# A change to a kernel

A Trainium2 kernel in Tile for eight cores. Each change is traced through the code before it is run; then its result is given, and at the end why.

## The inputs

From the reference program:

~~~python
D_MODEL = 2048
BATCH = 1
SEQ = 256
DEPTH = 1
CTX_LEN = 256
GRID_W = 64
RW_HEAD = 64
RW_WIDTH = D_MODEL // 2
RW_HEADS = RW_WIDTH // RW_HEAD
DECAY_LORA = 64
AAA_LORA = 64
CONV_W = 3
GN_EPS = 64e-5
MLA_HEADS = 8
QK_NOPE = 128
QK_ROPE = 64
QK_DIM = QK_NOPE + QK_ROPE
V_HEAD = 128
MLA_WIDTH = MLA_HEADS * V_HEAD
Q_LORA = 512
KV_LORA = 256
ROPE_BASE = 10000.0
Q_BLOCK = 128
EPS = 1e-6
IN_WIDTHS = (3 * RW_WIDTH,
             RW_WIDTH,
             2 * DECAY_LORA,
             2 * AAA_LORA,
             Q_LORA,
             KV_LORA,
             QK_ROPE,
             MLA_WIDTH,
             2 * D_MODEL)
IN_WIDTH = sum(IN_WIDTHS)
kernel_name = "hybrid_rwkv7_mla_prefix_dit_block"
f32 = jnp.float32
_drawn_inputs = setup_float32
def setup_float32(seed: int = 0) -> dict:
    key = jax.random.key(0)
    ks = iter(jax.random.split(key, 32))
    nrm = lambda shape, s: jax.random.normal(next(ks), shape, f32) * s
    D = D_MODEL
    conv_centre = jnp.array([0.0, 1.0, 0.0], f32)[None, :, None]
    return {
        "x": nrm((BATCH, SEQ, D), 1.0),
        "c": nrm((BATCH, D), 1.0),
        "ctx": nrm((BATCH, CTX_LEN, D), 1.0),
        "c_ctx": nrm((D,), 1.0),
        "norm_w": 1.0 + nrm((DEPTH, D), 0.05),
        "w_mod": nrm((DEPTH, D, 3 * D), 0.5 * D ** -0.5),
        "b_mod": nrm((DEPTH, 3 * D), 0.01),
        "w_in": nrm((DEPTH, D, IN_WIDTH), D ** -0.5),
        "conv_rkv": conv_centre + nrm((DEPTH, CONV_W, 3 * RW_WIDTH), 0.2),
        "w0": jax.random.uniform(next(ks), (DEPTH, 2, RW_WIDTH), f32, -4.0, 1.0),
        "w_decay_up": nrm((DEPTH, 2, DECAY_LORA, RW_WIDTH), 0.1 * DECAY_LORA ** -0.5),
        "a0": nrm((DEPTH, 2, RW_WIDTH), 0.5),
        "w_a_up": nrm((DEPTH, 2, AAA_LORA, RW_WIDTH), 0.5 * AAA_LORA ** -0.5),
        "k_k": 0.85 + nrm((DEPTH, RW_WIDTH), 0.05),
        "k_a": 1.0 + nrm((DEPTH, RW_WIDTH), 0.05),
        "r_k": nrm((DEPTH, RW_HEADS, RW_HEAD), 0.1),
        "ln_x_w": 1.0 + nrm((DEPTH, RW_WIDTH), 0.05),
        "ln_x_b": nrm((DEPTH, RW_WIDTH), 0.01),
        "q_norm_w": 1.0 + nrm((DEPTH, Q_LORA), 0.05),
        "w_uq": nrm((DEPTH, Q_LORA, MLA_HEADS * QK_DIM), Q_LORA ** -0.5),
        "kv_norm_w": 1.0 + nrm((DEPTH, KV_LORA), 0.05),
        "w_ukv": nrm((DEPTH, KV_LORA, MLA_HEADS * (QK_NOPE + V_HEAD)), KV_LORA ** -0.5),
        "q_gain": 1.0 + nrm((DEPTH, QK_DIM), 0.05),
        "k_gain": 1.0 + nrm((DEPTH, QK_DIM), 0.05),
        "w_branch_rwkv": nrm((DEPTH, RW_WIDTH, D), RW_WIDTH ** -0.5),
        "w_branch_mla": nrm((DEPTH, MLA_WIDTH, D), MLA_WIDTH ** -0.5),
        "w_out": nrm((DEPTH, D, D), D ** -0.5),
    }
def setup_float32(seed=0):
    import zlib
    import numpy as np
    out = dict(_drawn_inputs(seed))
    spreads = {}
    factors = {'c_ctx': 2.721,
     'norm_w': 3.056,
     'b_mod': 6.903,
     'w_decay_up': 64.0,
     'k_k': 200.0,
     'k_a': 5.99,
     'ln_x_w': 189.801,
     'ln_x_b': 200.0,
     'q_norm_w': 33.243,
     'w_uq': 6.361,
     'kv_norm_w': 34.882,
     'q_gain': 34.015,
     'k_gain': 34.458}
    for name, (base, spread) in spreads.items():
        noise = np.random.default_rng([zlib.crc32(name.encode()), seed]).standard_normal(out[name].shape)
        drawn = base * np.exp(spread * noise) if base else spread * noise
        out[name] = __import__('jax').numpy.asarray(drawn.astype(out[name].dtype))
    for name, factor in factors.items():
        out[name] = (out[name] * factor).astype(out[name].dtype)
    return out
def setup_inputs():
    return {k: jnp.asarray(v).astype(jnp.bfloat16) for k, v in setup_float32(0).items()}
~~~

## The kernel

This version passes the check below. Parts that the changes do not touch are left out, as marked.

~~~python
import numpy as np
import ml_dtypes
import concourse.bass as bass
import concourse.tile as tile
from concourse import mybir
ALL = ("core_a", "core_b", "hbm")
DUMP = None
def input_shard_spec():
    return {
        "w0": (None, None, ALL),
        "w_decay_up": (None, None, None, ALL),
        "a0": (None, None, ALL),
# ... lines 13 to 37 left out
    bf = np.concatenate([c.astype(np.float32) for c in cols], 1).astype(ml_dtypes.bfloat16)
# ... lines 39 to 55 left out
def kernel(tc, ins, outs):
    nc = tc.nc
    bf = mybir.dt.bfloat16
# ... lines 59 to 61 left out
    OP = mybir.AluOpType
    V, A, G, T = nc.vector, nc.scalar, nc.gpsimd, nc.tensor
# ... lines 64 to 70 left out
    def rsqrt(pool, out, v, n, name, iters=2, eng=None):
# ... lines 72 to 91 left out
    def after(inst, other, sync=True):
# ... lines 93 to 102 left out
    pspool = tc.tile_pool(name="ps", bufs=1, space=bass.MemoryType.PSUM)
    ET = mybir.EngineType
    manual = tc.manual_schedule(engines={ET.PE, ET.DVE, ET.Activation})
    with cpool as cp, wpool as wp, mpool as mp, pspool as pp, manual:
        def ps(shape, dt=f32, tag="rw"):
            return pp.tile(shape, dt, tag=tag, bufs={"rw": 2, "rd": 2, "pj": 2, "ml": 2}[tag], name=tag)
# ... lines 109 to 112 left out
        A.dma_start(out=rowsA[0:16, :], in_=ins["c"][0].rearrange("(r f) -> r f", f=128))
        A.dma_start(out=rowsA[16:32, :], in_=ins["c_ctx"][:].rearrange("(r f) -> r f", f=128))
        cb = cp.tile([128, cb_np.shape[1]], bf, name="cb")
        cbt = nc.inline_tensor(cb_np, name="cbt")
        A.dma_start(out=cb[:], in_=cbt[:, :])
        cf = cp.tile([128, 128], f32, name="cf")
        A.dma_start(out=cf[:], in_=nc.inline_tensor(cf_np, name="cft")[:, :])
        identf = cf[:]
        ident, LE, LT, GE, GT, HB = [cb[:, i * 128:(i + 1) * 128] for i in range(6)]
        Ipk, I64, B2 = cb[:, 768:800], cb[:, 800:864], cb[:, 864:866]
# ... lines 123 to 145 left out
        G.dma_start(out=rowsN[9:25, :], in_=ins["norm_w"][0].rearrange("(r f) -> r f", f=128))
# ... lines 147 to 154 left out
        G.dma_start(out=rows8[2:6, :], in_=ins["q_norm_w"][0].rearrange("(r f) -> r f", f=128))
        G.dma_start(out=rows8[6:8, :], in_=ins["kv_norm_w"][0].rearrange("(r f) -> r f", f=128))
        G.dma_start(out=oneh[:], in_=cbt[0:8, bass.ds(pid, 1)])
# ... lines 158 to 165 left out
        DTb = cp.tile([128, 2, 8, 128], bf, name="DTb")
# ... lines 167 to 175 left out
        def wload(name, n, off, step, gate=None, tag=None, parts=2, free=0):
            t = wp.tile([128, 16, n], bf, name=name, tag=tag or name)
            m = 16 // parts
            for hf in range(parts):
                i = SP.dma_start(
                    out=t[:, m * hf:m * hf + m, :],
                    in_=w_in[:, m * hf:m * hf + m, bass.ds(pid * step + off, n)] if step
                    else w_in[:, m * hf:m * hf + m, off:off + n],
                )
                if gate is not None and hf >= free:
                    after(i, gate)
            return t
        pr = ps([128, 32], bf, "ml")
# ... lines 189 to 211 left out
            prb = ps([128, 256], f32, "ml")
# ... lines 213 to 221 left out
        def xtrans(b, gs=(0, 1)):
            for g in gs:
                pt = ps([128, 8, 128], bf, ("rw", "rd", "pj", "rw")[b])
                for k in range(8):
                    kt = 8 * g + k
# ... lines 227 to 239 left out
        pmod = ps([128, 4, 2], f32, "ml")
# ... lines 241 to 252 left out
            pwarm = ps([128, 512], f32, "ml")
# ... lines 254 to 268 left out
        prn = ps([128, 29], bf, "rd")
# ... lines 270 to 283 left out
        pr2 = ps([128, 7], bf, "ml")
        T.transpose(pr2[:], rowsB[:], cb[0:7, 0:7])
        psc = ps([128, 1], f32, "ml")
# ... lines 287 to 300 left out
        hT = mp.tile([128, 16, 512], bf, name="hT", tag="hT")
# ... lines 302 to 329 left out
        loA = mp.tile([128, 8, 512], bf, name="loA", tag="loA")
        pl = ps([128, 512], f32, "rw")
        puk = ps([128, 512], f32, "rd")
# ... lines 333 to 342 left out
        lp = late.__enter__()
        lastlo = V.tensor_scalar(lo[:, 256:512], pl[:, 256:512], scol[:], None, OP.mult)
        broadcast(loA[:, :, 256:512], lo[:, 256:512], "lorc")
# ... lines 346 to 351 left out
        after(G.memset(DTb[:], 0.0), lastlo)
# ... lines 353 to 361 left out
        A.copy(ub_k[:, 0, 2:258], puk[:, 0:256])
        A.activation(losq[:], pl[:], AF.Square)
        proj(puk, w_k, 1)
        plss = ps([128, 4], f32, "ml")
# ... lines 366 to 368 left out
        lssA = mp.tile([128, 8, 4], f32, name="lssA")
        lastls = V.tensor_copy(lss[:], plss[:])
        broadcast(lssA[:], lss[:], "lss")
        w_v = wload("w_v", 128, 2048, 128, lastlo)
        cm = cp.tile([128, 5, 2, 32], mybir.dt.uint8, name="cm")
        after(SP.dma_start(
            out=cm[:].rearrange("p a b c -> p (a b c)"), in_=nc.inline_tensor(cm_np, name="cmt")[:, :]
        ), lastls)
        wuq = wp.tile([128, 4, 192], bf, name="wuq")
# ... lines 378 to 385 stand in the diff
        rope = cp.tile([128, 2, 2, 64], f32, name="rope")
        after(SP.dma_start(
            out=rope[:].rearrange("p a b c -> p (a b c)"), in_=nc.inline_tensor(rope_np, name="ropet")[:, :]
        ), lastls)
        w_zr = wload("w_zr", 128, 3072, 128, lastls)
        gb = mp.tile([128, 256], bf, name="gb")
        after(SP.dma_start(out=gb[:], in_=bm[bass.ds(pid * 256 + 4096, 256)].partition_broadcast(128)), lastls)
        w_zm = wload("w_zm", 128, 5184, 128, lastls, tag="w_v")
        w_gm = wload("w_gm", 256, 8256, 256, lastls)
        w_gr = wload("w_gr", 256, 6208, 256, lastls)
        wbm = wp.tile([128, 8, 256], bf, name="wbm", tag="w_lo")
        after(SP.dma_start(out=wbm[:], in_=ins["w_branch_mla"][0].rearrange("(kt p) n -> p kt n", p=128)), lastls)
        wbr = wp.tile([128, 8, 256], bf, name="wbr", tag="w_k")
        after(SP.dma_start(out=wbr[:], in_=ins["w_branch_rwkv"][0].rearrange("(kt p) n -> p kt n", p=128)), lastls)
        wo = wp.tile([128, 16, 256], bf, name="wo")
        after(SP.dma_start(out=wo[:], in_=ins["w_out"][0].rearrange("(kt p) n -> p kt n", p=128)), lastls)
        wg = wp.tile([128, 16, 256], bf, name="wg")
        after(SP.dma_start(out=wg[:], in_=w_mod[:, :, bass.ds(pid * 256 + 4096, 256)]), lastls)
# ... lines 404 to 406 left out
        ), lastls)
# ... lines 408 to 411 left out
        G.tensor_scalar(kah[:, 1:2], ka_c, -0.5, 1.0, OP.mult, OP.add)
# ... lines 413 to 427 left out
        puv = ps([128, 512], f32, "pj")
        pws = []
        def warm2(n):
            pwarm = ps([128, 512], f32, "pj")
# ... lines 432 to 434 left out
            pw = ps([128, 2, 256], f32, "ml" if hb else "rw")
# ... lines 436 to 449 left out
        A.activation(twd[:, 0:256], loA[:, 0, 0:256], AF.Tanh)
        A.copy(ub_k[:, 1, 2:258], puk[:, 256:512])
        mk_pw(0)
        thas = [lp.tile([128, 512], bf, tag="tha", bufs=2, name="tha") for _ in range(2)]
        def mk_tha(c):
            cs = slice(256 * c, 256 * c + 256)
            pa = ps([128, 2, 256], f32, "rd")
            for d in range(2):
                T.matmul(pa[:, d, :], wau[:, d, :], loA[:, 1, cs], start=True, stop=True)
            for d in range(2):
                A.activation(thas[d][:, cs], pa[:, d, :], AF.Tanh, scale=0.5, bias=a0h[:, d:d + 1])
        pkf = conv(1, ub_k, 2, "rw")
        mk_tha(0)
        A.activation(ksq[:], pkf, AF.Square, scale=kk_c)
        mk_lw(0)
        V.tensor_scalar(kx[:], pkf, kk_c, None, OP.mult)
        A.activation(twd[:, 256:512], loA[:, 0, 256:512], AF.Tanh)
        warm2(2)
        pss = ps([128, 8], f32, "ml")
# ... lines 469 to 471 left out
        V.tensor_scalar(kss[:], pss[:], 1e-12, None, OP.add)
        rsqrt(mp, krs[:], kss[:], 8, "rk")
# ... lines 474 to 477 left out
        bet = lp.tile([128, 2, 512], bf, name="bet", tag="bet")
        KK = lp.tile([128, 2, 512], bf, name="KK", tag="KK")
        bh = lp.tile([128, 2, 512], bf, name="bh")
        Kh = lp.tile([128, 2, 512], bf, name="Kh")
        rho = lp.tile([128, 2, 256], bf, name="rho")
        kms = lp.tile([128, 2, 256], bf, name="kms")
# ... lines 484 to 489 stand in the diff
            pc = ps([128, 512], f32, ("rw", "rd", "ml")[i])
            for b in range(4):
                T.matmul(pc[:, b * 128:b * 128 + 128], lw[:, b, d, :], allm[d][i], start=True, stop=True)
            keep[d][0].append(pc)
        for d in range(2):
# ... lines 495 to 502 left out
            V.tensor_scalar(na[:], thas[d][:], -0.5, -0.5, OP.mult, OP.add)
# ... lines 504 to 507 left out
        pkb = ps([128, 512], f32, "ml")
# ... lines 509 to 513 left out
        V.tensor_tensor(kkn[:], kx[:], pkb[:], OP.mult)
        V.tensor_copy(kT[:], pkf)
        cum(1, 0)
# ... lines 517 to 522 stand in the diff
            A.activation(E1[:], pcs[0][:], AF.Exp)
            A.activation(E3[:], pcs[1][:], AF.Exp, scale=-1.0)
            V.tensor_tensor(bn[:], na[:], kkn[:], OP.mult)
            V.tensor_tensor(kap[:, d, :], kkn[:], E1[:], OP.mult)
            V.tensor_tensor(bet[:, d, :], bn[:], E3[:], OP.mult)
# ... lines 528 to 536 left out
        for d in range(2):
            pcs, E2, E4, bn, km, fm, E3 = keep[d][:7]
            G.tensor_scalar(fm[:], thas[d][:], kah[:, 0:1], kah[:, 1:2], OP.mult, OP.add)
            G.tensor_tensor(km[:], fm[:], kT[:], OP.mult)
            G.tensor_tensor(KK[:, d, :], km[:], E3[:], OP.mult)
        Rt = lp.tile([128, 2, 8, 128], bf, name="Rt", tag="Rt")
        bht = lp.tile([128, 8, 128], bf, name="bht", tag="thw", bufs=2)
        Kht = lp.tile([128, 8, 128], bf, name="Kht", tag="kap2")
        Vt = lp.tile([128, 4, 128], bf, name="Vt")
        NT = lp.tile([128, 2, 8, 128], bf, name="NT", tag="NT")
        AkT = lp.tile([128, 2, 8, 128], bf, name="AkT", tag="AkT")
        Bb = lp.tile([128, 2, 4, 128], bf, name="Bb", tag="lw")
        Bk = lp.tile([128, 2, 4, 128], bf, name="Bk", tag="thw", bufs=2)
        X = lp.tile([128, 2, 8, 32], bf, name="X")
        DT = lp.tile([128, 2, 8, 32], bf, name="DT")
        TR = lp.tile([128, 2, 8, 128], bf, name="TR")
        def tposes(src, tag="rw"):
# ... lines 554 to 558 left out
        def amat(dst, lhs, rhs, h, half, mask, tag, pool=False):
            pm = ps([128, 2, 2, 128], f32, tag)
# ... lines 561 to 581 left out
            px = ps([128, 8, 32], f32, "rd")
# ... lines 583 to 585 left out
        def st_dt(h):
            V.transpose(DT[:, h].rearrange("p s c -> p (s c)"), D[:, h].rearrange("p s c -> p (s c)"))
            for q in range(4):
                V.tensor_copy(
                    DTb[32 * q:32 * q + 32, h, :, 32 * q:32 * q + 32], DT[32 * q:32 * q + 32, h]
# ... lines 591 to 593 left out
        def st_px2(h):
            px = ps([128, 8, 32], f32, "rd")
            for s in range(8):
                T.matmul(px[:, s, :], DTb[:, h, s, :], X[:, h, s, :], start=True, stop=True)
            pxs[h] = px
        fills = []
        pur = ps([128, 512], f32, "pj")
        def f_r(part):
            return lambda: proj(pur, w_r, 0, range(4 * part, 4 * part + 4))
        def fill(n=1):
            for _ in range(n):
                if fills:
                    fills.pop(0)()
        def f_rt():
            ptk = tposes(kap)
            A.copy(Rt[:, :, :, 0:64], ptk[:].rearrange("p s (h c) -> p h s c", h=2))
        def f_vt():
            ptv = ps([128, 4, 128], bf, "rw")
            for b in range(4):
                T.transpose(ptv[:, b, :], vT[:, b * 128:b * 128 + 128], ident)
            A.copy(Vt[:], ptv[:])
        def f_ak(h, half):
            return lambda: amat(AkT, KK, kap, h, half, strict, "rw", True)
        def f_pak(h):
            def run():
                pak = ps([128, 8, 64], f32, "rw")
                for s in range(8):
                    T.matmul(
                        pak[:, s, :], AkT[:, h, s, :], Vt[:, s // 2, 64 * h:64 * h + 64], start=True, stop=True
# ... lines 623 to 672 stand in the diff
                for f in fs:
                    f()
            return run
        def evac_u(pu, ub, S):
            A.copy(ub[:, :, 2:258], pu.rearrange("p (s t) -> p s t", s=S))
        def f_vconv():
            st["pv"] = conv(2, ub_v, 2, "pj")
        def f_vT():
            A.copy(vT[:], st["pv"])
        def f_rc():
            evac_u(pur[:, 0:256], ub_r, 1)
        def f_rconv():
            st["pr"] = conv(0, ub_r, 1, "pj")
        def f_rT():
            A.copy(rT[:], st["pr"])
        Pd = [
            lp.tile([128, 8, 64], bf, tag="tha" if q < 2 else "na", bufs=2, name="Pd") for q in range(4)
        ]
        def mk_pd(E, q):
            return E.tensor_tensor(
                Pd[q][:], I64.unsqueeze(1).to_broadcast([128, 8, 64]),
# ... lines 694 to 702 left out
            def run():
                st_tp[name] = tposes(src, tag)
            return run
        def f_rt():
            ptk = tposes(kap)
            A.copy(Rt[:, :, :, 0:64], ptk[:].rearrange("p s (h c) -> p h s c", h=2))
        def f_bh(d):
            def run():
                V.tensor_tensor(bh[:, d, :], keep[d][3][:], keep[d][2][:], OP.mult)
            return run
        def f_bht():
            ptb = tposes(bh, "rw")
            A.copy(bht[:], ptb[:])
        def f_kht():
            ptK = tposes(Kh, "rw")
            A.copy(Kht[:], ptK[:])
        f_bh(0)()
        f_bh(1)()
        for h in range(2):
# ... lines 722 to 727 stand in the diff
        st_pred(0, 0)
        mk_pd(V, 0)
# ... lines 730 to 735 stand in the diff
                pm = ps([128, 2, 2, 128], f32, "rw")
                for b2 in range(2):
                    b = 2 * half + b2
                    for d in range(2):
                        T.matmul(
                            pm[:, b2, d, :], KK[64 * h:64 * h + 64, d, b * 128:b * 128 + 128],
                            kap[64 * h:64 * h + 64, d, b * 128:b * 128 + 128], start=True, stop=True,
                        )
                st["ak", h, half] = pm
            return run
        def ev_ak(h, half):
            def run():
                dv = AkT[:, h, 4 * half:4 * half + 4, :].rearrange("p (b d) c -> p b d c", d=2)
                mk = strict[:].unsqueeze(1).to_broadcast([128, 2, 2, 128])
                A.copy(dv, st["ak", h, half][:])
                pmask.append(G.tensor_tensor(dv, dv, mk, OP.mult))
            return run
        def pe_vt():
            st["vt"] = ps([128, 4, 128], bf, "rw")
            for b in range(4):
                T.transpose(st["vt"][:, b, :], vT[:, b * 128:b * 128 + 128], ident)
        def ev_vt():
            A.copy(Vt[:], st["vt"][:])
        def pe_pak(h):
            def run():
                st["pak"] = ps([128, 8, 64], f32, "rw")
                for s in range(8):
                    T.matmul(
                        st["pak"][:, s, :], AkT[:, h, s, :], Vt[:, s // 2, 64 * h:64 * h + 64],
                        start=True, stop=True,
                    )
            return run
        def ev_pak(h):
            return lambda: A.copy(Rt[:, h, :, 64:128], st["pak"][:])
        def pe_tp(name, src):
            def run():
                st[name] = tposes(src, "rw")
            return run
        def nop():
            pass
        slots = [
# ... lines 777 to 789 stand in the diff
            V.transpose(DT[:, h].rearrange("p s c -> p (s c)"), D[:, h].rearrange("p s c -> p (s c)"))
        def st_dtb(h):
            for q in range(4):
                V.tensor_copy(
                    DTb[32 * q:32 * q + 32, h, :, 32 * q:32 * q + 32], DT[32 * q:32 * q + 32, h]
# ... lines 795 to 813 left out
            sb[1]()
        st_dta(0)
        st_pred(1, 4)
# ... lines 817 to 824 stand in the diff
        prod = lp.tile([128, 256], bf, name="prod")
# ... lines 826 to 871 stand in the diff
        def f_qt():
            pq = ps([128, 4, 128], f32, "pj")
            for s in range(4):
                for h in range(2):
                    hh = slice(64 * h, 64 * h + 64)
                    T.matmul(pq[hh, s, :], TR[:, h, s, 0:64], Bb[:, h, s, :], start=True, stop=True)
            V.tensor_tensor(
                QT[:].rearrange("p (b d) t -> p b d t", d=2), pq[:].rearrange("p (b d) t -> p b d t", d=2),
                rho[:].rearrange("p d (b t) -> p b d t", t=128), OP.add,
            )
        py = []
        def f_intra(h):
            def run():
                py.append(ps([128, 256], f32, "rw"))
                hh = slice(64 * h, 64 * h + 64)
                for b in range(2):
                    for d in range(2):
                        s = 2 * b + d
                        o = py[h][hh, b * 128:b * 128 + 128]
                        T.matmul(o, Vt[:, b, hh], Bk[:, h, s, :], start=d == 0 and b == 0, stop=False)
                        T.matmul(o, TR[:, h, s, 64:128], Bb[:, h, s, :], start=False, stop=False)
            return run
        zs = {}
        def f_z(w, name, part):
            def run():
                if part == 0:
                    zs[name] = ps([128, 512], f32, "pj")
                proj(zs[name], w, 0, range(4 * part, 4 * part + 4))
                if part == 3:
                    pz = zs[name][:, 0:256]
                    th = lp.tile([128, 256], bf, name=name + "_th")
                    A.activation(th[:], pz, AF.Tanh, scale=0.5)
                    V.tensor_scalar(th[:], th[:], 0.5, 0.5, OP.mult, OP.add)
                    z = lp.tile([128, 256], bf, name=name + "_z")
                    V.tensor_tensor(z[:], th[:], pz, OP.mult)
                    zs[name] = z
# ... lines 908 to 910 left out
        def f_hc():
            pcf = ps([128, 256], f32, "pj")
            T.matmul(pcf[:], HB, prod[:], start=True, stop=True)
# ... lines 914 to 923 stand in the diff
        tmp = lp.tile([128, 2, 2, 64], f32, name="ropetmp", tag="E4", bufs=2)
        tm2 = lp.tile([128, 2, 2, 64], f32, name="ropetm2", tag="E4", bufs=2)
        qx = lp.tile([128, 2, 3, 128], bf, name="qx", tag="qraw")
        kx4 = lp.tile([128, 4, 4, 128], bf, name="kx4", tag="kvraw")
# ... lines 928 to 948 stand in the diff
        def f_qn():
            for b in range(2):
                V.scalar_tensor_tensor(
                    qn[:, b, :], qraw[:, b, :], rq[:, b:b + 1], gains[:, 0, :], OP.mult, OP.mult
                )
            for b in range(4):
                A.activation(vt2[:, b, :], kvraw[:, b, 128:256], AF.Copy, scale=rq[:, 2 + b:3 + b])
        def f_kn():
            for b in range(4):
                V.scalar_tensor_tensor(
                    kn[:, b, 0:128], kvraw[:, b, 0:128], rk2[:, 4 + b:5 + b], gains[:, 1, 0:128], OP.mult, OP.mult
                )
                V.scalar_tensor_tensor(
                    kn[:, b, 128:192], krr[:, b, :], rk2[:, b:b + 1], gains[:, 1, 128:192], OP.mult, OP.mult
                )
        def f_rope(i):
            src = (qn, kn)[i]
            def run():
                rot = src[:, 0:2, 128:192]
                rv = rot.rearrange("p b (a w f) -> p b a w f", a=2, w=2)
                tv = tmp[:, i].rearrange("p b (a w f) -> p b a w f", a=2, w=2)
                sv = rope[:, :, 1, :].rearrange("p b (a w f) -> p b a w f", a=2, w=2)
                for w in range(2):
                    G.tensor_tensor(tv[:, :, :, w, :], rv[:, :, :, 1 - w, :], sv[:, :, :, w, :], OP.mult)
                G.tensor_tensor(tm2[:, i], rot, rope[:, :, 0, :], OP.mult)
                G.tensor_tensor(rot, tm2[:, i], tmp[:, i], OP.add)
            return run
        def f_split(i):
            x4, src, n = ((qx, qn, 2), (kx4, kn, 4))[i]
            def run():
                if n == 4:
                    G.memset(kx4[:, :, 3, 64:128], 0.0)
                A.copy(x4[:, :, 0, :], src[:, :, 0:128])
                G.tensor_tensor(x4[:, :, 1, :], src[:, :, 0:128], x4[:, :, 0, :], OP.subtract)
                A.copy(x4[:, :, 2, 0:64], src[:, :, 128:192])
                lo_dst = x4[:, :, 2, 64:128] if n == 2 else x4[:, :, 3, 0:64]
                V.tensor_tensor(lo_dst, src[:, :, 128:192], x4[:, :, 2, 0:64], OP.subtract)
                if n == 4:
                    V.tensor_copy(kx4[:, :, 2, 64:128], kx4[:, :, 2, 0:64])
            return run
        def f_tq():
            ptq = ps([128, 6, 128], bf, "ml")
# ... lines 991 to 993 left out
        def f_tk(hb):
            def run():
                ptk4 = ps([128, 2, 4, 128], bf, "ml")
                for b2 in range(2):
                    for i in range(4):
                        T.transpose(ptk4[:, b2, i, :], kx4[:, 2 * hb + b2, i, :], ident)
                (A.copy if hb else V.tensor_copy)(
                    kT4[:].rearrange("p i b t -> p b i t")[:, 2 * hb:2 * hb + 2], ptk4[:]
                )
            return run
# ... lines 1004 to 1009 left out
                    att[b] = ps([128, 512], f32, "ml")
# ... lines 1011 to 1023 left out
            def run():
                P = lp.tile([128, 512], bf, tag="E3", bufs=2, name="P")
                sm = mp.tile([128, 1], f32, tag="sm", bufs=2, name="sm")
                A.activation(P[:], att[b][:], AF.Exp, bias=att["mx", b][:], scale=scale, accum_out=sm[:])
                V.reciprocal(sm[:], sm[:])
                V.tensor_scalar(P[:], P[:], sm[:], None, OP.mult)
                att["P", b] = P
            return run
        def f_pt(b):
            def run():
                ptp = ps([128, 4, 128], bf, "ml")
                for j in range(4):
                    T.transpose(ptp[:, j, :], att["P", b][:, j * 128:j * 128 + 128], ident)
                V.tensor_copy(PT[:, :, b * 128:b * 128 + 128], ptp[:])
# ... lines 1038 to 1040 left out
        def f_om():
            pom = ps([128, 256], f32, "ml")
            for j in range(4):
                T.matmul(pom[:], vt2[:, j, :], PT[:, j, :], start=j == 0, stop=j == 3)
            V.tensor_tensor(o_m[:], pom[:], zs["zm"][:], OP.mult)
            broadcast(omA[:], o_m[:], "oml")
        gates = lp.tile([128, 4, 256], bf, name="gates", tag="KK")
        pgs = {}
        def f_g(j, part):
            w = w_gr if j < 2 else w_gm
            def run():
                if part == 0:
                    pgs[j] = ps([128, 256], f32, "pj")
                for kt in range(4 * part, 4 * part + 4):
                    T.matmul(
                        pgs[j][:], w[:, kt, (j % 2) * 128:(j % 2) * 128 + 128], hT[:, kt, 0:256],
                        start=kt == 0, stop=kt == 15,
                    )
                if part == 3:
                    A.activation(gates[:, j, :], pgs[j][:], AF.Tanh, scale=0.5)
                    V.tensor_scalar(gates[:, j, :], gates[:, j, :], 0.5, 0.5, OP.mult, OP.add)
            return run
        gx = mp.tile([128, 256], f32, name="gx")
        def f_gx():
            pgm = ps([128, 256], f32, "pj")
            for kt in range(16):
                T.matmul(
# ... lines 1068 to 1090 stand in the diff
                    zs[name] = ps([128, 512], f32, "pj")
                proj(zs[name], w, 0, range(2 * part, 2 * part + 2))
                if part == 7:
                    pz = zs[name][:, 0:256]
                    th = lp.tile([128, 256], bf, name=name + "_th")
                    A.activation(th[:], pz, AF.Tanh, scale=0.5)
                    V.tensor_scalar(th[:], th[:], 0.5, 0.5, OP.mult, OP.add)
                    z = lp.tile([128, 256], bf, name=name + "_z")
                    V.tensor_tensor(z[:], th[:], pz, OP.mult)
                    zs[name] = z
            return run
        def f_gg(j, part):
            w = w_gr if j < 2 else w_gm
            def run():
                if part == 0:
                    pgs[j] = ps([128, 256], f32, "pj")
                for kt in range(2 * part, 2 * part + 2):
                    T.matmul(
                        pgs[j][:], w[:, kt, (j % 2) * 128:(j % 2) * 128 + 128], hT[:, kt, 0:256],
                        start=kt == 0, stop=kt == 15,
                    )
                if part == 7:
# ... lines 1113 to 1126 stand in the diff
        Z = lp.tile([128, 16, 2, 64], bf, name="Z", tag="Rt")
        orders = [
# ... lines 1129 to 1139 stand in the diff
                T.matmul(
                    py[h][64 * h:64 * h + 64, b * 128 + 32 * q:b * 128 + 32 * q + 32], zin(h, d, k),
                    QT[64 * h:64 * h + 64, 2 * b + d, 32 * q:32 * q + 32], start=False, stop=k == 15 and d == 1,
                )
        for k in range(1, 15):
# ... lines 1145 to 1157 stand in the diff
        inter(15, 0)
        inter(15, 1)
        fill(99)
        yb = lp.tile([128, 256], bf, name="yb")
        V.tensor_copy(yb[0:64, :], py[0][0:64, :])
        A.copy(yb[64:128, :], py[1][64:128, :])
        dump(yb[:], "y")
        pyc = ps([128, 256], f32, "rw")
        T.matmul(pyc[:], HC, yb[:], start=True, stop=True)
        ysq = lp.tile([128, 256], bf, name="ysq")
        A.activation(ysq[:], pyc[:], AF.Square)
        yc = lp.tile([128, 256], f32, name="yc", tag="E1", bufs=2)
        V.tensor_tensor(yc[:], pyc[:], Gc[:], OP.mult)
        pvr = ps([128, 4], f32, "rd")
# ... lines 1172 to 1178 left out
        pnb = ps([128, 256], f32, "rd")
# ... lines 1180 to 1186 left out
        V.tensor_tensor(o_r[:], yc[:], Hc[:], OP.add)
# ... lines 1188 to 1190 left out
        fill(99)
        mm = lp.tile([128, 2, 256], f32, name="mm", tag="bet")
        for j in range(2):
            pb = ps([128, 256], f32, "pj")
# ... lines 1195 to 1198 left out
        for b in range(2):
            ts = slice(128 * b, 128 * b + 128)
            mg = lp.tile([128, 2, 128], bf, name="mg", tag="kT" if b else "ksq")
            for j in range(2):
                pb = ps([128, 128], f32, "pj")
# ... lines 1204 to 1208 left out
            mgA = mp.tile([128, 8, 256], bf, name=f"mgA{b}", tag="hT" if b else "omA")
# ... lines 1210 to 1215 left out
            pf = ps([128, 256], f32, "rw")
# ... lines 1217 to 1225 left out
            finA = mp.tile([128, 8, 256], bf, name=f"finA{b}", tag="loA" if b else "orA")
# ... lines 1227 to 1231 left out
~~~

## The check

Each version is built for the chip and then run in the instruction-level simulator with its race detector on. The run must end, and the outputs must be finite and agree with the reference within bounds. A version can fail by a data race, a semaphore race, a deadlock, NaN or inf, wrong values, a read of memory that it has not written, or a refusal by the build. The simulator fills memory that was never written with NaN and refuses most reads of bytes that still belong to an earlier tile. Tile gives a tile its slot at its first write; tiles of one tag take their slots in the order in which the code first writes them, while other ready work may be reordered; a deadlock over slots is found when the kernel is built.

## Change 1, to the kernel above

~~~diff
--- before.py
+++ after.py
@@ -378,8 +378,8 @@
         wukv = wp.tile([128, 2, 256], bf, name="wukv")
         after(SP.dma_start(out=wuq[:], in_=ins["w_uq"][0].rearrange("(kt p) n -> p kt n", p=128)), lastls)
         after(SP.dma_start(out=wukv[:], in_=ins["w_ukv"][0].rearrange("(kt p) n -> p kt n", p=128)), lastls)
+        w_kr = wload("w_kr", 64, 5120, 0, lastls)
         w_r = wload("w_r", 128, 0, 128, lastls)
-        w_kr = wload("w_kr", 64, 5120, 0, lastls)
         gains = mp.tile([128, 2, 192], bf, name="gains")
         after(SP.dma_start(out=gains[:, 0, :], in_=ins["q_gain"][0].partition_broadcast(128)), lastls)
         after(SP.dma_start(out=gains[:, 1, :], in_=ins["k_gain"][0].partition_broadcast(128)), lastls)
@@ -484,6 +484,79 @@
         PC = lp.tile([128, 4, 4, 2], bf, name="PC")
         vT = lp.tile([128, 512], bf, name="vT")
         rT = lp.tile([128, 256], bf, name="rT")
+        lsum = mp.tile([128, 6], f32, name="lsum")
+        qraw = lp.tile([128, 2, 192], f32, name="qraw", tag="qraw")
+        kvraw = lp.tile([128, 4, 256], f32, name="kvraw", tag="kvraw")
+        krr = lp.tile([128, 4, 64], f32, name="krr")
+        scq = lp.tile([128, 192], bf, name="scq")
+        scr = lp.tile([128, 192], bf, name="scr")
+        sq = mp.tile([128, 10], f32, name="sq")
+        st = {}
+        def f_q(b):
+            def run():
+                if b == 0:
+                    st["q"] = ps([128, 2, 192], f32, "pj")
+                for i in range(4):
+                    T.matmul(
+                        st["q"][:, b, :], loA[:, 2 + i, b * 128:b * 128 + 128], wuq[:, i, :],
+                        start=i == 0, stop=i == 3,
+                    )
+                if b == 1:
+                    A.copy(qraw[:], st["q"][:])
+            return run
+        def f_kv(b):
+            def run():
+                if b % 2 == 0:
+                    st["kv"] = ps([128, 2, 256], f32, "pj")
+                for i in range(2):
+                    T.matmul(
+                        st["kv"][:, b % 2, :], loA[:, 6 + i, b * 128:b * 128 + 128],
+                        wukv[:, i, :], start=i == 0, stop=i == 1,
+                    )
+                if b % 2:
+                    A.copy(kvraw[:, b - 1:b + 1, :], st["kv"][:])
+            return run
+        def f_kr(b):
+            def run():
+                if b == 0:
+                    st["kr"] = ps([128, 4, 64], f32, "ml")
+                for kt in range(16):
+                    T.matmul(
+                        st["kr"][:, b, :], hT[:, kt, b * 128:b * 128 + 128], w_kr[:, kt, :],
+                        start=kt == 0, stop=kt == 15,
+                    )
+                if b == 3:
+                    A.copy(krr[:], st["kr"][:])
+            return run
+        vq = mp.tile([128, 6], f32, name="vq")
+        rq = mp.tile([128, 6], f32, name="rq")
+        vk = mp.tile([128, 4], f32, name="vk")
+        rk2 = mp.tile([128, 8], f32, name="rk2")
+        def f_lsum():
+            V.reduce_sum(
+                lsum[:, 0:2], lssA[:, 2:6, 0:2].rearrange("p r b -> p b r"), axis=mybir.AxisListType.X
+            )
+            V.tensor_tensor(lsum[:, 2:6], lssA[:, 6, :], lssA[:, 7, :], OP.add)
+        def f_sqa(*idx):
+            def run():
+                for i in idx:
+                    if i < 2:
+                        A.activation(scr[:], qraw[:, i, :], AF.Square, accum_out=sq[:, i:i + 1])
+                    elif i < 6:
+                        A.activation(scr[:, 0:128], kvraw[:, i - 2, 0:128], AF.Square, accum_out=sq[:, i:i + 1])
+                    else:
+                        A.activation(scr[:, 0:64], krr[:, i - 6, :], AF.Square, accum_out=sq[:, i:i + 1])
+            return run
+        def f_rq():
+            V.tensor_scalar(vq[:, 0:2], lsum[:, 0:2], 1e-6 / 512, 1e-12, OP.mult, OP.add)
+            V.scalar_tensor_tensor(vq[:, 0:2], sq[:, 0:2], 1.0 / 192, vq[:, 0:2], OP.mult, OP.add)
+            V.tensor_scalar(vq[:, 2:6], lsum[:, 2:6], 1.0 / 256, 1e-6, OP.mult, OP.add)
+            rsqrt(mp, rq[:], vq[:], 6, "rq", eng=G)
+        def f_vk():
+            G.tensor_tensor(vk[:], rq[:, 2:6], rq[:, 2:6], OP.mult)
+            G.tensor_tensor(vk[:], vk[:], sq[:, 2:6], OP.mult)
+            G.tensor_tensor(vk[:], vk[:], sq[:, 6:10], OP.add)
+            G.tensor_scalar(vk[:], vk[:], 1.0 / 192, 1e-6, OP.mult, OP.add)
         keep = []
         allm = ((LT, LE, GT), (GT, GE, LT))
         def cum(d, i):
@@ -517,6 +590,8 @@
         cum(1, 1)
         cum(0, 2)
         cum(1, 2)
+        f_q(0)()
+        f_q(1)()
         proj(puv, w_v, 0, range(6, 16))
         for d in range(2):
             pcs, E2, E4, bn, km, fm, E3, E1, na = keep[d]
@@ -623,50 +698,6 @@
                     )
                 A.copy(Rt[:, h, :, 64:128], pak[:])
             return run
-        lsum = mp.tile([128, 6], f32, name="lsum")
-        qraw = lp.tile([128, 2, 192], f32, name="qraw", tag="qraw")
-        kvraw = lp.tile([128, 4, 256], f32, name="kvraw", tag="kvraw")
-        krr = lp.tile([128, 4, 64], f32, name="krr")
-        scq = lp.tile([128, 192], bf, name="scq")
-        scr = lp.tile([128, 192], bf, name="scr")
-        sq = mp.tile([128, 10], f32, name="sq")
-        st = {}
-        def f_q(b):
-            def run():
-                if b == 0:
-                    st["q"] = ps([128, 2, 192], f32, "ml")
-                for i in range(4):
-                    T.matmul(
-                        st["q"][:, b, :], loA[:, 2 + i, b * 128:b * 128 + 128], wuq[:, i, :],
-                        start=i == 0, stop=i == 3,
-                    )
-                if b == 1:
-                    A.copy(qraw[:], st["q"][:])
-            return run
-        def f_kv(b):
-            def run():
-                if b % 2 == 0:
-                    st["kv"] = ps([128, 2, 256], f32, "ml")
-                for i in range(2):
-                    T.matmul(
-                        st["kv"][:, b % 2, :], loA[:, 6 + i, b * 128:b * 128 + 128],
-                        wukv[:, i, :], start=i == 0, stop=i == 1,
-                    )
-                if b % 2:
-                    A.copy(kvraw[:, b - 1:b + 1, :], st["kv"][:])
-            return run
-        def f_kr(b):
-            def run():
-                if b == 0:
-                    st["kr"] = ps([128, 4, 64], f32, "ml")
-                for kt in range(16):
-                    T.matmul(
-                        st["kr"][:, b, :], hT[:, kt, b * 128:b * 128 + 128], w_kr[:, kt, :],
-                        start=kt == 0, stop=kt == 15,
-                    )
-                if b == 3:
-                    A.copy(krr[:], st["kr"][:])
-            return run
         pmask = []
         def f_seq(*fs):
             def run():
@@ -722,6 +753,9 @@
             amat(NT, bet, kap, h, 0, strict, "ml" if h else "rw")
             amat(NT, bet, kap, h, 1, strict, "ml" if h else "rw")
         f_rt()
+        f_kv(0)()
+        f_kv(1)()
+        f_sqa(0, 1)()
         proj(puv, w_v, 1, range(0, 5))
         st_px1(0, 0)
         proj(puv, w_v, 1, range(5, 14))
@@ -730,6 +764,10 @@
         st_px1(1, 0)
         proj(puv, w_v, 1, range(14, 16))
         evac_u(puv[:], ub_v, 2)
+        f_lsum()
+        f_kv(2)()
+        f_kv(3)()
+        f_rq()
         st_pred(1, 0)
         def pe_ak(h, half):
             def run():
@@ -777,13 +815,12 @@
             (f_seq(pe_ak(0, 0), pe_ak(0, 1)), f_seq(ev_ak(0, 0), ev_ak(0, 1))),
             (f_vconv, f_vT),
             (f_seq(pe_ak(1, 0), pe_ak(1, 1)), f_seq(ev_ak(1, 0), ev_ak(1, 1))),
-            (f_seq(f_r(0), pe_vt), ev_vt),
-            (f_r(1), nop),
-            (f_seq(f_r(2), pe_tp("bht", bh)), lambda: A.copy(bht[:], st["bht"][:])),
-            (f_seq(f_r(3), pe_pak(0)), f_seq(ev_pak(0), f_rc)),
+            (f_seq(pe_vt, f_kr(0)), ev_vt),
+            (f_kr(1), nop),
+            (pe_tp("bht", bh), lambda: A.copy(bht[:], st["bht"][:])),
+            (f_seq(pe_pak(0), f_kr(2)), ev_pak(0)),
             (f_seq(pe_pak(1), pe_tp("kht", Kh)), f_seq(ev_pak(1), lambda: A.copy(Kht[:], st["kht"][:]))),
         ]
-        fills += [f_rconv, f_seq(f_rT, f_q(0), f_q(1)), f_kv(0), f_kv(1), f_kv(2), f_kv(3)]
         def st_x(h):
             A.copy(X[:, h], pxs[h][:])
         def st_dta(h):
@@ -817,8 +854,58 @@
         st_dtb(0)
         st_dta(1)
         st_dtb(1)
-        fill()
-        fill()
+        f_kr(3)()
+        f_sqa(2, 3, 4, 5)()
+        f_r(0)()
+        for h in range(2):
+            for half in range(2):
+                ptr = ps([128, 4, 128], f32, "rd" if h else "rw")
+                for s4 in range(4):
+                    s = 4 * half + s4
+                    T.matmul(ptr[:, s4, :], DTb[:, h, s, :], Rt[:, h, s, :], start=True, stop=True)
+                (V.tensor_copy if half == 0 else A.copy)(TR[:, h, 4 * half:4 * half + 4, :], ptr[:])
+        f_r(1)()
+        f_r(2)()
+        f_r(3)()
+        f_rc()
+        Mt = lp.tile([128, 4, 8, 64], bf, name="Mt", tag="NT")
+        Bh = lp.tile([128, 4, 8, 64], bf, name="Bh", tag="AkT")
+        def pe_m(q, half, tag):
+            pm = ps([128, 4, 64], f32, tag)
+            r = slice(32 * q, 32 * q + 32)
+            for h in range(2):
+                hh = slice(64 * h, 64 * h + 64)
+                for s4 in range(4):
+                    s = 4 * half + s4
+                    T.matmul(
+                        pm[hh, s4, :], TR[r, h, s, 0:64], bht[r, s, hh], start=True, stop=True,
+                        tile_position=(32 * q, 64 * h),
+                    )
+            V.tensor_tensor(
+                Mt[:, q, 4 * half:4 * half + 4], pm[:], Pd[q][:, 4 * half:4 * half + 4], OP.add
+            )
+        def pe_b(q, half, tag):
+            pb = ps([128, 4, 64], f32, tag)
+            r = slice(32 * q, 32 * q + 32)
+            for h in range(2):
+                hh = slice(64 * h, 64 * h + 64)
+                for s4 in range(4):
+                    s = 4 * half + s4
+                    T.matmul(
+                        pb[hh, s4, :], Kht[r, s, hh], Vt[r, s // 2, hh], start=True, stop=False,
+                        tile_position=(32 * q, 64 * h),
+                    )
+                    T.matmul(
+                        pb[hh, s4, :], bht[r, s, hh], TR[r, h, s, 64:128], start=False, stop=True,
+                        tile_position=(32 * q, 64 * h),
+                    )
+            A.copy(Bh[:, q, 4 * half:4 * half + 4], pb[:])
+        for q, tag in ((0, "rd"), (3, "rd"), (1, "pj"), (2, "rw")):
+            pe_b(q, 1, tag)
+        for q, tag in ((1, "ml"), (2, "ml"), (0, "rw"), (3, "rd")):
+            pe_m(q, 1, tag)
+        f_rconv()
+        f_rT()
         for d in range(2):
             G.tensor_tensor(rho[:, d, :], rT[:], keep[d][1][:], OP.mult)
         rkt = lp.tile([128, 256], bf, name="rkt")
@@ -826,46 +913,6 @@
         G.tensor_tensor(kms[:, 0, :], keep[0][4][:, 0:256], keep[1][4][:, 0:256], OP.add)
         G.tensor_scalar(rkt[:], rT[:], rk_c, None, OP.mult)
         G.tensor_tensor(prod[:], rkt[:], kms[:, 0, :], OP.mult)
-        for h in range(2):
-            for half in range(2):
-                ptr = ps([128, 4, 128], f32, "rd" if h else "rw")
-                for s4 in range(4):
-                    s = 4 * half + s4
-                    T.matmul(ptr[:, s4, :], DTb[:, h, s, :], Rt[:, h, s, :], start=True, stop=True)
-                (V.tensor_copy if half == 0 else A.copy)(TR[:, h, 4 * half:4 * half + 4, :], ptr[:])
-        Mt = lp.tile([128, 4, 8, 64], bf, name="Mt", tag="NT")
-        Bh = lp.tile([128, 4, 8, 64], bf, name="Bh", tag="AkT")
-        pms, pbs = {}, {}
-        for q, tag in ((1, "rw"), (2, "rw"), (0, "ml"), (3, "ml")):
-            pms[q] = ps([128, 8, 64], f32, tag)
-            r = slice(32 * q, 32 * q + 32)
-            for h in range(2):
-                hh = slice(64 * h, 64 * h + 64)
-                for s in range(8):
-                    T.matmul(
-                        pms[q][hh, s, :], TR[r, h, s, 0:64], bht[r, s, hh], start=True, stop=True,
-                        tile_position=(32 * q, 64 * h),
-                    )
-            V.tensor_tensor(Mt[:, q, 4:8], pms[q][:, 4:8], Pd[q][:, 4:8], OP.add)
-        for q, tag in ((0, "rd"), (3, "rd"), (1, "pj"), (2, "pj")):
-            pbs[q] = ps([128, 8, 64], f32, tag)
-            r = slice(32 * q, 32 * q + 32)
-            for h in range(2):
-                hh = slice(64 * h, 64 * h + 64)
-                for s in range(8):
-                    T.matmul(
-                        pbs[q][hh, s, :], Kht[r, s, hh], Vt[r, s // 2, hh], start=True, stop=False,
-                        tile_position=(32 * q, 64 * h),
-                    )
-                    T.matmul(
-                        pbs[q][hh, s, :], bht[r, s, hh], TR[r, h, s, 64:128], start=False, stop=True,
-                        tile_position=(32 * q, 64 * h),
-                    )
-            A.copy(Bh[:, q, 4:8], pbs[q][:, 4:8])
-        for q in (1, 2, 0, 3):
-            V.tensor_tensor(Mt[:, q, 0:4], pms[q][:, 0:4], Pd[q][:, 0:4], OP.add)
-        for q in (0, 3, 1, 2):
-            A.copy(Bh[:, q, 0:4], pbs[q][:, 0:4])
         QT = lp.tile([128, 4, 128], bf, name="QT", tag="twd")
         def f_b(dst, lhs, h):
             return lambda: amat(dst, lhs, rho, h, 0, incl, "pj")
@@ -914,10 +961,6 @@
             V.tensor_tensor(Hc[:], pcf[:], vT[:, 0:256], OP.mult)
             V.scalar_tensor_tensor(Hc[:], Hc[:], lnb_c, zs["zr"][:], OP.add, OP.mult)
             V.tensor_scalar(Gc[:], zs["zr"][:], lnw_c, None, OP.mult)
-        vq = mp.tile([128, 6], f32, name="vq")
-        rq = mp.tile([128, 6], f32, name="rq")
-        vk = mp.tile([128, 4], f32, name="vk")
-        rk2 = mp.tile([128, 8], f32, name="rk2")
         qn = lp.tile([128, 2, 192], f32, name="qn")
         kn = lp.tile([128, 4, 192], f32, name="kn")
         vt2 = lp.tile([128, 4, 128], bf, name="vt2")
@@ -928,21 +971,6 @@
         qT4 = lp.tile([128, 2, 3, 128], bf, name="qT4")
         kT4 = lp.tile([128, 4, 4, 128], bf, name="kT4")
         PT = lp.tile([128, 4, 256], bf, name="PT")
-        def f_sq():
-            for b in range(2):
-                A.activation(scr[:], qraw[:, b, :], AF.Square, accum_out=sq[:, b:b + 1])
-            for b in range(4):
-                A.activation(scr[:, 0:128], kvraw[:, b, 0:128], AF.Square, accum_out=sq[:, 2 + b:3 + b])
-                A.activation(scr[:, 0:64], krr[:, b, :], AF.Square, accum_out=sq[:, 6 + b:7 + b])
-        def f_rq():
-            V.tensor_scalar(vq[:, 0:2], lsum[:, 0:2], 1e-6 / 512, 1e-12, OP.mult, OP.add)
-            V.scalar_tensor_tensor(vq[:, 0:2], sq[:, 0:2], 1.0 / 192, vq[:, 0:2], OP.mult, OP.add)
-            V.tensor_scalar(vq[:, 2:6], lsum[:, 2:6], 1.0 / 256, 1e-6, OP.mult, OP.add)
-            rsqrt(mp, rq[:], vq[:], 6, "rq", eng=G)
-            G.tensor_tensor(vk[:], rq[:, 2:6], rq[:, 2:6], OP.mult)
-            G.tensor_tensor(vk[:], vk[:], sq[:, 2:6], OP.mult)
-            G.tensor_tensor(vk[:], vk[:], sq[:, 6:10], OP.add)
-            G.tensor_scalar(vk[:], vk[:], 1.0 / 192, 1e-6, OP.mult, OP.add)
         def f_rk():
             rsqrt(mp, rk2[:, 0:4], vk[:], 4, "rk2", eng=G)
             G.tensor_tensor(rk2[:, 4:8], rk2[:, 0:4], rq[:, 2:6], OP.mult)
@@ -1068,23 +1096,8 @@
                     pgm[:], sc[:, kt, 0:1].to_broadcast([128, 128]), wg[:, kt, :], start=kt == 0, stop=kt == 15
                 )
             V.tensor_tensor(gx[:], pgm[:], gb[:], OP.add)
-        def f_lsum():
-            V.reduce_sum(
-                lsum[:, 0:2], lssA[:, 2:6, 0:2].rearrange("p r b -> p b r"), axis=mybir.AxisListType.X
-            )
-            V.tensor_tensor(lsum[:, 2:6], lssA[:, 6, :], lssA[:, 7, :], OP.add)
         def f_bp(dst, lhs, h):
             return lambda: amat(dst, lhs, rho, h, 0, incl, "pj", True)
-        def f_sqa(*idx):
-            def run():
-                for i in idx:
-                    if i < 2:
-                        A.activation(scr[:], qraw[:, i, :], AF.Square, accum_out=sq[:, i:i + 1])
-                    elif i < 6:
-                        A.activation(scr[:, 0:128], kvraw[:, i - 2, 0:128], AF.Square, accum_out=sq[:, i:i + 1])
-                    else:
-                        A.activation(scr[:, 0:64], krr[:, i - 6, :], AF.Square, accum_out=sq[:, i:i + 1])
-            return run
         def f_zz(w, name, part):
             def run():
                 if part == 0:
@@ -1113,14 +1126,18 @@
                     A.activation(gates[:, j, :], pgs[j][:], AF.Tanh, scale=0.5)
                     V.tensor_scalar(gates[:, j, :], gates[:, j, :], 0.5, 0.5, OP.mult, OP.add)
             return run
-        fill(99)
-        fills += [f_seq(f_b(Bb, bet, 0), f_lsum), f_seq(f_kr(0), f_sqa(0)), f_seq(f_b(Bb, bet, 1), f_sqa(1)), f_kr(1),
-                  f_seq(f_bp(Bk, KK, 0), f_sqa(2)), f_kr(2), f_seq(f_bp(Bk, KK, 1), f_sqa(3)), f_kr(3), f_qt, f_sqa(4, 5),
-                  f_intra(0), f_seq(f_intra(1), f_sqa(6, 7)), f_sqa(8, 9), f_rq]
-        fills += [f_zz(w_zr, "zr", i) for i in range(8)] + [f_rk, f_hc, f_qn]
-        fills += [f_zz(w_zm, "zm", i) for i in range(2)] + [f_kn, f_rope(0), f_rope(1)]
-        fills += [f_zz(w_zm, "zm", i) for i in range(2, 8)] + [f_split(0), f_split(1)]
-        fills += [f_gg(2, i) for i in range(8)] + [f_tq, f_tk(0), f_tk(1)]
+        def f_mx(q, tag):
+            return lambda: pe_m(q, 0, tag)
+        def f_bx(q, tag):
+            return lambda: pe_b(q, 0, tag)
+        fills += [f_seq(f_mx(1, "ml"), f_sqa(6, 7)), f_seq(f_mx(2, "ml"), f_sqa(8, 9)), f_bx(0, "pj"), f_bx(3, "pj"),
+                  f_seq(f_b(Bb, bet, 0), f_vk), f_b(Bb, bet, 1), f_seq(f_bp(Bk, KK, 0), f_rk), f_bp(Bk, KK, 1),
+                  f_mx(0, "ml"), f_bx(1, "ml"), f_mx(3, "ml"), f_bx(2, "ml"),
+                  f_qt, f_seq(f_intra(0), f_intra(1), f_qn), f_kn]
+        fills += [f_zz(w_zr, "zr", i) for i in range(4)] + [f_rope(0), f_rope(1)]
+        fills += [f_zz(w_zr, "zr", i) for i in range(4, 8)] + [f_hc, f_split(0), f_split(1)]
+        fills += [f_zz(w_zm, "zm", i) for i in range(8)]
+        fills += [f_tq, f_tk(0), f_tk(1)] + [f_gg(2, i) for i in range(8)]
         fills += [f_sc(0, 0), f_sc(0, 1), f_sc(0, 2), f_sm(0), f_sc(1, 0), f_sc(1, 1), f_sc(1, 2), f_sm(1)]
         fills += [f_gg(3, i) for i in range(8)] + [f_pt(0), f_pt(1), f_om]
         fills += [f_gg(j, i) for j in (0, 1) for i in range(8)]
@@ -1129,11 +1146,18 @@
             [(b, q) for b in (2, 3, 0, 1) for q in range(4)],
             [(b, q) for b in (3, 2, 1, 0) for q in (3, 2, 1, 0)],
         ]
+        Bf = Bh[:].rearrange("p q s c -> p (q s) c")
+        def bidx(d, k):
+            b, q = orders[d][k]
+            return 8 * q + 2 * b + d
+        def slot(d, k):
+            if k <= 1:
+                return d
+            return int(bidx(d, k - 1) > bidx(1 - d, k - 1))
         def zin(h, d, k):
             if k == 1:
-                b, q = orders[d][0]
-                return Bh[64 * h:64 * h + 64, q, 2 * b + d, :]
-            return Z[64 * h:64 * h + 64, k, d, :]
+                return Bf[64 * h:64 * h + 64, bidx(d, 0), :]
+            return Z[64 * h:64 * h + 64, k, slot(d, k), :]
         def inter(k, h):
             for d in range(2):
                 b, q = orders[d][k]
@@ -1145,13 +1169,21 @@
             for h in range(2):
                 hh = slice(64 * h, 64 * h + 64)
                 pz = ps([128, 2, 64], f32, "rd")
-                for d in range(2):
+                ii = sorted(bidx(d, k) for d in range(2))
+                bsl = Bf[hh, ii[0]:ii[1] + 1:ii[1] - ii[0], :]
+                if h == 1:
+                    for e in range(2):
+                        T.matmul(pz[hh, e, :], I64[hh, :], Bf[hh, ii[e], :], start=e == 0, stop=False)
+                for e in range(2):
+                    d = [d for d in range(2) if slot(d, k + 1) == e][0]
                     b, q = orders[d][k]
-                    T.matmul(pz[hh, d, :], I64[hh, :], Bh[hh, q, 2 * b + d, :], start=d == 0, stop=False)
-                for d in range(2):
-                    b, q = orders[d][k]
-                    T.matmul(pz[hh, d, :], Mt[hh, q, 2 * b + d, :], zin(h, d, k), start=False, stop=d == 1)
-                (V.tensor_copy if h == 0 else A.copy)(Z[hh, k + 1], pz[hh])
+                    T.matmul(
+                        pz[hh, e, :], Mt[hh, q, 2 * b + d, :], zin(h, d, k), start=h == 0 and e == 0, stop=e == 1
+                    )
+                if h == 0:
+                    V.tensor_tensor(Z[hh, k + 1], pz[hh], bsl, OP.add)
+                else:
+                    A.copy(Z[hh, k + 1], pz[hh])
                 if k >= 8:
                     inter(k, h)
                 fill()
~~~

### Trace

1. Hunks in order.
- `w_kr` now loads ahead of `w_r` on the SP queue.
- The q/kv/kr helpers, `lsum`, `sq`, `vq`, `rq`, `vk`, `rk2`, `f_sqa`, `f_rq` and new `f_vk` move up. `st["q"]` and `st["kv"]` change PSUM tag from "ml" to "pj".
- `f_q(0)`, `f_q(1)` run after the `cum` calls. `f_kv`, `f_sqa(0, 1)`, `f_lsum`, `f_rq` run among the `puv` projections.
- Slots: `f_r` leaves, `f_kr(0..2)` enters. The early `fills` entry goes.
- `f_kr(3)`, `f_sqa(2..5)`, `f_r(0..3)`, `f_rc`, `f_rconv`, `f_rT` become direct calls around the TR loop.
- `Mt`/`Bh` are built per half by `pe_m`/`pe_b` with [128,4,64] PSUM tiles, half 1 at once and half 0 in `fills`.
- The fill list is reordered.
- The recurrence gets `Bf`, `bidx`, `slot`. For h=0 the Bh addition moves from an identity matmul to `V.tensor_tensor`.

2. SP order. Could PE wait for a weight queued behind a slot that PE itself must free? `w_zm` uses tag "w_v" and so waits for the last `proj(puv, w_v, ...)`. The weights needed before that point are `wuq` and `wukv`. They, `w_kr` and `w_r` are all written above `w_zm`, gated only by `lastls`. No cycle.

3. Tag "pj", two banks. From `warm2(2)` on, first writes run: the warm tile, `puv`, `q`, `kv`(0,1), `kv`(2,3), the conv of `f_vconv`, `pur`, `pe_b(1,1)`, conv of r, then fills. While `puv` is live, `q` takes the other bank and is freed by `A.copy(qraw[:], st["q"][:])`. `kv`(0,1) follows and is freed by its copy. `evac_u(puv[:], ub_v, 2)` precedes `f_kv(2)`. `pur = ps(...)` is named early, but its slot comes at the write in `f_r(0)`; `f_rc()` drains it before `f_rconv()`. Never more than two are live.

4. Tag "ml". `st["kr"]` stays open from `f_kr(0)` in the slots to `f_kr(3)`. The printed code writes no other "ml" tile in that span: vt, bht, pak and kht use "rw", px "rd", conv "pj". Lines 795 to 813 are not shown; one bank remains free beside kr in any case. Each `f_kr(b)` completes its 16 steps before the next `start`. A `first_mm` matmul clears bits and not data, as the Trainium skill's PSUM page states, so finished columns survive.

5. Does each moved read have its writer first? `f_sqa(0, 1)` follows the copy to `qraw`. `f_lsum` and then `f_rq` read `lssA` and `sq[:, 0:2]`, both written earlier. `sq[:, 2:6]` comes from `f_sqa(2, 3, 4, 5)` after `f_kv(3)`. `sq[:, 6:10]` comes from fills 1 and 2, and `f_vk` is in fill 5. `f_rk` is in fill 7, `f_qn` in 14, `f_kn` in 15, the ropes and splits later. `qx` shares "qraw" and `kx4` shares "kvraw": `f_split` is placed after `f_qn` and `f_kn`, the last readers. Names are defined before their calls; `f_seq`, absent from the moved block, is used only below its own definition.

6. Buffers reused by tag. `Mt` takes "NT" and `Bh` takes "AkT"; AkT's last shown reader is `pe_pak(1)` in the last slot, before `pe_b`. `Z` takes "Rt" (2048 elements in both), whose last reader is the TR loop. A new overlap: `Bk` (fill 7) is first written while `bht` is still needed by fills 9 to 12, and both use tag "thw". With `bufs=2`, `bht` holds one slot and the other belonged to a temporary whose writer lies in unseen lines; the printed decay stage that feeds `cum` has finished by then. The lines shown leave `Bk` a slot without waiting for `bht`.

7. `pe_m` and `pe_b`. A tile is 4·64 fp32 = 1 KiB, inside one bank. Each tile uses a single row group `32 * q` and column groups 0 and 64, so two row tiles never share a live tile. In `pe_b` the Kht matmul starts and the bht matmul adds to the same columns immediately, before the next `start`. The readers `V.tensor_tensor(Mt..., pm[:], Pd...)` and `A.copy(Bh...)` have one PSUM input each.

8. Is half 0 ready when needed? `orders[0]` visits b=2,3 for k=0..7 and then 0,1; `orders[1]` visits 3,2 and then 1,0. So s≥4, half 1, serves k≤7 in both directions. At k=8 the reads are q=0 b=0 and q=3 b=1, half 0. Two `fill()` calls per k give 14 fills after k=7. Fills 1 to 4 and 9 to 12 are exactly the eight half-0 builds, 13 is `f_qt`, and 14 holds `f_intra(0)` and `f_intra(1)`. Thus `inter(8, 0)`, which runs before the 15th fill, finds `QT`, `py[0]` and `py[1]`. The margin is zero, but the count is exact; a `fill()` preceding the loop could only advance it.

9. Indices. `Bf` flattens (q s), so 8q+2b+d names `Bh[:, q, 2b+d]`. At k=1: d=0 is (2,1), 12; d=1 is (3,2), 23. The slice 12:24:11 gives 12 and 23. At k=8: d=0 (0,0) is 0, d=1 (1,3) is 27; 0:28:27 gives 0 and 27. At k=14: d=0 (1,2) is 18, d=1 (0,1) is 9; 9:19:9 gives 9 and 18, with d=1 in slot 0. The parity of d keeps the step nonzero, and a step of 1 would also give two entries. `slot(d, k+1)` ranks the same `bidx(d, k)`, and `zin` reads `slot(d, k)`, so the state stored for d at k is the one read back. For k=1 `zin` bypasses Z. Z[2] to Z[15] are written before their reads.

10. Flags for h=0. e=0 has `start` true, clearing the bank's bits on partitions 0 to 63; e=1 lacks it and finds clear bits in columns 64 to 127, so it overwrites. Then `V.tensor_tensor(Z[hh, k + 1], pz[hh], bsl, OP.add)` adds Bh, with one PSUM and one SBUF input, a legal form. For h=1 the identity matmuls run first and Mt's accumulate with `start` false. Both yield Bh + M·z.

11. Remaining "rw" and "rd" use. `py` occupies both "rw" banks from fill 14 to the `yb` copies; no printed later fill asks for "rw", and `pyc` follows those copies. `pz` alternates on "rd" with a reader each turn. Tag "ml" in fills is drained by each helper before `f_tq`. `f_hc` follows all eight zr parts, and `f_om` follows zm. `pms` and `pbs` have no printed use left.

12. Weighing. No step leaves a fault. The riskiest new access is the half-0 read of `Mt` and `Bh` at k=8 with `inter(8, 0)` needing `py`; it closes on the 14 fills ending in `f_seq(f_intra(0), f_intra(1), f_qn)`. The remaining doubt lies in unseen lines, such as the slot loop and the "thw" temporaries. The forecast is that the version passes.

Verdict before the run: it passes the check (chance of passing: 84 in 100).

### Result

The version passed the check.

## Why change 1 passed

A near version read memory that it had not written, or went out of bounds:

~~~text
concourse.bass_interp.WorkerFailure: Worker process crashed during simulation: 2 (exit code 1), 3 (exit code 1), 4 (exit code 1), 5 (exit code 1), 6 (exit code 1), 7 (exit code 1), 8 (exit code 1)
Worker 2 raised RuntimeError: Attempt to read data for sbuf tensor sq_724 (id: 109) accessed memory that's uninitialized
(The other workers' errors are in this exception's `raised`, and on stderr.)
~~~

From that version to this one:

~~~diff
--- before.py
+++ after.py
@@ -1131,5 +1131,5 @@
         def f_bx(q, tag):
             return lambda: pe_b(q, 0, tag)
-        fills += [f_mx(1, "ml"), f_mx(2, "ml"), f_bx(0, "pj"), f_bx(3, "pj"),
+        fills += [f_seq(f_mx(1, "ml"), f_sqa(6, 7)), f_seq(f_mx(2, "ml"), f_sqa(8, 9)), f_bx(0, "pj"), f_bx(3, "pj"),
                   f_seq(f_b(Bb, bet, 0), f_vk), f_b(Bb, bet, 1), f_seq(f_bp(Bk, KK, 0), f_rk), f_bp(Bk, KK, 1),
                   f_mx(0, "ml"), f_bx(1, "ml"), f_mx(3, "ml"), f_bx(2, "ml"),
~~~

The change splits the old `f_rq`. The part that combines the key squares becomes `f_vk`. The columns of `sq` were already written by `f_sqa` calls in the old fill list (the removed one-shot `f_sq` has no printed call), and the change rewrites that list, so each column needs a writer in its new place. Columns 0 to 5 have direct calls, `f_sqa(0, 1)` and `f_sqa(2, 3, 4, 5)`. Columns 6 to 9 are written only through the fills.

`f_vk` reads them in `G.tensor_tensor(vk[:], vk[:], sq[:, 6:10], OP.add)`. The line that keeps it right is `f_seq(f_mx(1, "ml"), f_sqa(6, 7)), f_seq(f_mx(2, "ml"), f_sqa(8, 9))`: fills 1 and 2, ahead of `f_vk` in fill 5. Their source `krr` is complete, because `f_kr(3)()` has issued `A.copy(krr[:], st["kr"][:])` before any fill runs.

The near version differs only in that line: it has bare `f_mx(1, "ml"), f_mx(2, "ml")`, so nothing writes `sq[:, 6:10]`. Its message says `sq_724` "accessed memory that's uninitialized". It names the tensor but no instruction; the reader is likely that `OP.add` line, the only printed read of those columns.

The deciding rule, that such a read of never-written SBUF is refused, comes from the stated check and the message.

On a chip. No chip run of this version is shown, and a pass in the simulator leaves that open.

The trace in hindsight. Step 5 decided it: it placed the writers of `sq[:, 6:10]` in fills 1 and 2 and `f_vk` in fill 5, the exact point the near version breaks.

A false phrase, in step 1: "`f_lsum`, `f_rq` run among the `puv` projections". `f_lsum()`, `f_kv(2)()`, `f_kv(3)()` and `f_rq()` come after the last of them, `proj(puv, w_v, 1, range(14, 16))`, and after `evac_u`. Step 3 uses the right order.

Recounted and correct: 14 fills after k=7; slices 12:24:11, 0:28:27 and 9:19:9; 2048 elements; 1 KiB.

Step 4 (lines 795 to 813) and step 6 (the other "thw" occupant) rested on left-out lines; the pass settles both for the simulator. Step 12 ranked the k=8 read riskiest; no run shows that one failing.

To carry over. When per-column statistics calls and their reader are moved between a fill list and direct calls, list every column that the reader takes and find a call ahead of it that writes each one.
